# A change to a kernel

A Trainium2 kernel in raw Bass. Each change is traced through the code before it is run; then its result is given, and at the end why.

## The inputs

From the reference program:

~~~python
D_MODEL = 1024
BATCH = 1
SEQ = 256
DEPTH = 1
DEC_BATCH = 8
DEC_SEQ = 8
PAST_LEN = 2048
PAGE_SIZE = 128
W_LRU = D_MODEL
N_LRU_BLOCKS = 8
LRU_BLOCK = W_LRU // N_LRU_BLOCKS
CONV_WIDTH = 4
LRU_C = 8.0
RWKV_HEAD = 64
N_RWKV_HEADS = D_MODEL // RWKV_HEAD
W_RWKV = N_RWKV_HEADS * RWKV_HEAD
LORA_W = 64
LORA_A = 64
LORA_G = 160
RWKV_COLS = 3 * W_RWKV + LORA_W + LORA_A + LORA_G
GN_EPS = 64e-5
IN_COLS = 2 * W_LRU + RWKV_COLS + 2 * D_MODEL
N_GROUPS = 4
EXPERTS_PER_GROUP = 8
N_EXPERTS = N_GROUPS * EXPERTS_PER_GROUP
D_EXPERT = 256
TOP_K_INNER = 2
NORM_EPS = 1e-6
kernel_name = 'hawk_rwkv7_hier_moe_step'
~~~

The reference program's inputs, by name, type and shape:

~~~text
x_prompt: float32 [1, 256, 1024]
x_sample: float32 [8, 8, 1024]
state_conv: float32 [1, 8, 3, 1024]
state_lru: float32 [1, 8, 1024]
state_shift: float32 [1, 8, 3360]
state_wkv: float32 [1, 8, 16, 64, 64]
norm1: float32 [1, 1024]
w_in: float32 [1, 1024, 7456]
conv_w: float32 [1, 4, 1024]
conv_b: float32 [1, 1024]
lru_wx: float32 [1, 8, 128, 128]
lru_bx: float32 [1, 1024]
lru_wa: float32 [1, 8, 128, 128]
lru_ba: float32 [1, 1024]
lru_a_param: float32 [1, 1024]
rwkv_mu: float32 [1, 3360]
rwkv_w0: float32 [1, 1024]
rwkv_w2: float32 [1, 64, 1024]
rwkv_a0: float32 [1, 1024]
rwkv_a2: float32 [1, 64, 1024]
rwkv_g2: float32 [1, 160, 1024]
rwkv_k_k: float32 [1, 1024]
rwkv_k_a: float32 [1, 1024]
rwkv_r_k: float32 [1, 16, 64]
rwkv_ln_w: float32 [1, 1024]
rwkv_ln_b: float32 [1, 1024]
w_out: float32 [1, 1024, 1024]
norm2: float32 [1, 1024]
router_group: float32 [1, 1024, 4]
router_group_b: float32 [1, 4]
router_expert: float32 [1, 1024, 32]
router_expert_b: float32 [1, 32]
exp_gate: float32 [1, 32, 1024, 256]
exp_up: float32 [1, 32, 1024, 256]
exp_down: float32 [1, 32, 256, 1024]
final_norm: float32 [1024]
~~~

## The kernel

This version passes the check below. Parts that the changes do not touch are left out, as marked.

~~~python
from contextlib import ExitStack
import concourse.bass as bass
from concourse import mybir
F32 = mybir.dt.float32
I32 = mybir.dt.int32
U32 = mybir.dt.uint32
ALU = mybir.AluOpType
ACT = mybir.ActivationFunctionType
AX = mybir.AxisListType
P = 128
D = 1024
KC = D // P
NPROMPT = 256
NB, TB = 8, 8
NSAMPLE = NB * TB
N = NPROMPT + NSAMPLE
TILES = [(0, 128), (128, 128), (256, 64)]
HEAD = 64
PAIRS = 8
CH = 32
NCH = NPROMPT // CH
RWKV = 3 * D + 64 + 64 + 160
NMU = 27
# ... lines 24 to 26 left out
NG, NE_G, NE, DE = 4, 8, 32, 256
CAP = 64
NOV = (2 * N) // (CAP + 1)
ROWS = (NE + NOV) * CAP
COL = {"lx": 0, "ly": D, "r": 2 * D, "k": 3 * D, "v": 4 * D, "gl": 2 * D + RWKV, "gr": 3 * D + RWKV}
NEXT = ("zw", "r", "za", "k", "v", "ss", "lx")
TURN = [("ly", "a"), ("bon", "a"), ("zw", "a"), ("za", "a"), ("r", "a"), ("k", "a"), ("gx", "a"), ("v", "a"),
        ("ga", "a"), ("ss", "d"), ("gl", "a"), ("g", "d"), ("gr", "a"), ("mean", "d"), ("lx", "a"), ("var", "a")]
# ... lines 35 to 37 left out
        self.order, self.before = order, [x[1] for x in before]
# ... lines 39 to 45 left out
AHEAD = Products([(n, dict(TURN)[n]) for n in ("r", "zw", "za", "k", "v", "ss", "lx")], [])
FULL = Products(TURN, AHEAD.order)
LAST = Products([x for x in TURN if x[0] not in NEXT], AHEAD.order)
VEC = {"conv_w": 0, "conv_b": 32, "lru_bx": 40, "lru_ba": 48, "a_param": 56, "w0": 64, "a0": 72,
# ... lines 50 to 61 stand in the diff
    r = np.arange(P)[:, None]
    q = np.arange(P)[None, :]
    def put(name, a):
        c[:a.shape[0], CONST[name][0]:CONST[name][0] + a.shape[1]] = a
    put("ident", (r == q) * 1.0)
    put("blk", (r // HEAD == q // HEAD) * 1.0)
    put("blkmean", (r // HEAD == q // HEAD) / HEAD)
    same = r // CH == q // CH
    strict, incl = same & (r < q), same & (r <= q)
    put("maskp", np.concatenate([strict, incl, strict, incl], 1) * 1.0)
    r6, q6 = r[:64], q[:, :64]
    same6 = r6 // TB == q6 // TB
    put("masks", np.concatenate([same6 & (r6 < q6), same6 & (r6 <= q6)] * 2, 1) * 1.0)
    lev = []
    for k in range(5):
        m = 1 << k
        lev.append((r // (2 * m) == q // (2 * m)) & (r // m % 2 == 0) & (q // m % 2 == 1))
    put("lev", np.concatenate(lev, 1) * 1.0)
# ... lines 80 to 90 left out
    put("j9", np.tile(np.arange(NOV), (P, 1)))
    put("misc", np.tile([[-0.5 * E_M05, GN_EPS, EPS, 1.0]], (P, 1)))
    ids = (np.arange(P)[:, None] + P * np.arange(3)[None]).astype(np.float32)
    return c, ids
class Chain:
    def __init__(self, eng, sem, i=0, per=0, before=0):
        self.eng, self.sem, self.base, self.n = eng, sem, (i * per + before if per else 0), 0
    def go(self, ins):
        ins.then_inc(self.sem, 1)
        self.n += 1
    def wait(self):
        self.eng.wait_ge(self.sem, self.base + self.n)
    def step(self, ins):
        self.go(ins)
        self.wait()
# ... lines 106 to 108 left out
def hawk_rwkv7_moe(nc, a, o):
    ctx = ExitStack()
    with ctx:
# ... lines 112 to 114 left out
        def S(name):
            if name not in sems:
                sems[name] = ctx.enter_context(nc.semaphore("s_" + name))
            return sems[name]
        bank = [ctx.enter_context(nc.psum_tensor(f"bank{j}", [P, 512], F32)) for j in range(8)]
        consts = sb("consts_sb", [P, NCONST])
        def C(name):
            return consts[:, CONST[name][0]:CONST[name][1]]
        ident, blk = C("ident"), C("blk")
        lev = C("lev").rearrange("p (k t) -> p k t", k=5)
        misc = C("misc")
        vrows = sb("vrows", [P, P])
        murows = sb("murows", [NMU, P])
        vT = sb("vT", [P, P])
        muT = sb("muT", [P, NMU])
        half = sb("half", [P, 32])
        ls4 = sb("ls4", [P, 8])
        lst = sb("lst", [P, 3, 8])
        cvT = sb("cvT", [P, KC, 32])
        shT = sb("shT", [P, NMU, NB])
# ... lines 135 to 138 left out
        xt = scratch2[:, :].rearrange("p (t d) -> p t d", t=3)
        scratch = sb("scratch", [P, 4096])
        xn = scratch[:, 0:3 * D].rearrange("p (t d) -> p t d", t=3)
        strows = scratch[0:32, 3 * D:4 * D]
        scratch3 = sb("scratch3", [P, 4096])
        shrows, rowP = scratch3[0:NB, 0:RWKV], scratch3[0:9, 0:NMU * P]
        xnT = sb("xnT", [P, KC, N])
        merged = sb("merged", [P, KC, N])
        wall = sb("wall", [P, len(COL) * KC * P])
        wbuf = {n: wall[:, j * KC * P:(j + 1) * KC * P].rearrange("p (k c) -> p k c", k=KC) for j, n in enumerate(COL)}
# ... lines 149 to 160 left out
        pad3 = sb("pad3", [P, 355])
# ... lines 162 to 186 left out
        Sst = part(NCH + 1, P)
# ... lines 188 to 199 left out
        mflat = merged[:].rearrange("p k n -> p (k n)")
# ... lines 201 to 215 left out
        rw = sb("rw", [P, KC, NG + NE])
        rb = sb("rb", [NG + NE, 1])
        lgT = sb("lgT", [NG + NE, N])
        lg = sb("lg", [P, 3, NG + NE])
        r1 = sb("r1", [P, 3, 24])
        dg, cg, ohg = sb("dg", [P, 3, NG]), sb("cg", [P, 3, NG]), sb("ohg", [P, 3, NG])
        le, leg, cand = sb("le", [P, 3, NE_G, NG]), sb("leg", [P, 3, NE_G]), sb("cand", [P, 3, NE_G])
        oh = [sb("oh1", [P, 3, NE_G]), sb("oh2", [P, 3, NE_G])]
        OH = [sb("OH1", [P, 3, NG, NE_G]), sb("OH2", [P, 3, NG, NE_G])]
        Mk, slot = sb("Mk", [P, 3, NE]), sb("slot", [P, 3, NE])
        cnt, xe, incl, exb = (sb(n, [P, NE]) for n in ("cnt", "xe", "incl", "exb"))
        le9 = ams[0:1].rearrange("p a b -> p (a b)")[:, 0:NOV * NE].rearrange("p (j e) -> p j e", j=NOV)
# ... lines 228 to 230 left out
        ids = sb("ids_sb", [P, 3])
        zu = sb("zu", [P, 32])
        tabr = ams[0:NE + NOV].rearrange("p a b -> p (a b)")[:, 448:448 + CAP]
        idx = sb("idx", [CAP, NE + NOV], U32)
        idxo = sb("idxo", [CAP, 1], U32)
# ... lines 236 to 242 stand in the diff
        def tpbank(L, name):
            return bank[L.bank(name)][:, 0:N]
        def tp_ready(eng, L, i, name):
            eng.wait_ge(S("tp"), L.made(i, name))
# ... lines 247 to 249 left out
        def seq(ap, at, pad, a0, a1):
            return ap[:, at:at + NB * (pad + TB)].rearrange("p (b t) -> p b t", b=NB)[:, :, a0:a1]
        def s88(ap):
            return ap.rearrange("p (b t) -> p b t", b=NB)
# ... lines 254 to 293 stand in the diff
            def next_loads(i, p):
                if i is not None:
                    free(i, "lx")
                for n in ("r", "k", "v", "lx"):
                    src = w_in[:, :, bass.ds(p * P + COL[n], P)]
                    if i is None and n == "lx":
                        sp.wait_ge(S("pre_mm"), 3)
                    sp.dma_start(wbuf[n][:], src).then_inc(S("w_" + n), 16)
                for dst, src in small:
                    sp.dma_start(dst, src[:, bass.ds(p * P, P)]).then_inc(S("w2a2_in"), 16)
            def free(i, n):
                if isinstance(i, int) and i == 0:
                    sp.wait_ge(S("tp"), AHEAD.made(0, n))
                else:
                    sp.wait_ge(S("tp"), FULL.made(i + -1, n))
            def own_loads(i, first):
                for n in ["ly", "gl", "gr"]:
                    src = w_in[:, :, bass.ds(i * P + COL[n], P)]
                    if not first:
                        sp.wait_ge(S("tp"), FULL.made(i + -1, n))
                    sp.dma_start(wbuf[n][:], src).then_inc(S("w_" + n), 16)
                    if n == "ly":
# ... lines 316 to 320 left out
                for j, name in enumerate(("lru_wx", "lru_wa")):
                    src = a[name][0].rearrange("n d e -> d n e")[:, bass.ds(i, 1), :].rearrange("d n e -> d (n e)")
                    sp.dma_start(wxa[:, j, :], src).then_inc(S("wxa_in"), 16)
                for dst, src in lora:
                    src = src[:, bass.ds(i * P, P)]
# ... lines 326 to 331 stand in the diff
                next_loads(i, i + 1)
            own_loads(PAIRS - 1, False)
            for j, n in enumerate(COL):
                sp.wait_ge(S("tp"), FULL.made(PAIRS - 2, n) if n in NEXT else LAST.made(PAIRS - 1, n))
                sp.dma_start(wo[j], a["w_out"][0, j * P:j * P + P, :]).then_inc(S("w_" + n), 16)
            sp.wait_ge(S("merged"), PAIRS)
            sp.wait_ge(S("sout"), PAIRS)
            sp.dma_start(wo[7], a["w_out"][0, 7 * P:8 * P, :]).then_inc(S("wo_in"), 16)
            sp.dma_start(x1[:, 0:2, :], a["x_prompt"][0].rearrange("(t p) d -> p t d", p=P)).then_inc(S("x1_in"), 16)
            sp.dma_start(x1[0:64, 2, :], a["x_sample"].rearrange("b t d -> (b t) d")).then_inc(S("x1_in"), 16)
            sp.dma_start(norm2b, a["norm2"].broadcast_to([P, D])).then_inc(S("x1_in"), 16)
            def gu_src(name, e):
                return a[name][0].rearrange("e (p k) f -> p e (k f)", k=KC)[:, bass.ds(e, 1), :].rearrange("p e x -> p (e x)")
            def dn_src(e):
                return a["exp_down"][0].rearrange("e (j p) d -> p e j d", p=P)[:, bass.ds(e, 1)].rearrange("p e j d -> p (e j) d")
            def weights(j, e, sem, before=None):
                if before is not None:
                    sp.wait_ge(S("gu"), before)
                for g, name in enumerate(("exp_gate", "exp_up")):
# ... lines 351 to 371 left out
            sp.dma_start(fnb, a["final_norm"].rearrange("(a d) -> a d", a=1).broadcast_to([P, D])).then_inc(S("fn_in"), 16)
# ... lines 373 to 379 left out
        def _(pool):
            def pair(i, first):
# ... lines 382 to 402 left out
                for t in range(2):
                    nc.gpsimd.tensor_tensor(bex[:, t], tm[:, t, 1, None, :].broadcast_to([P, 4, P]),
                                            C("cm")[:, :, None].broadcast_to([P, 4, P]), ALU.mult).then_inc(S("bex"), 1)
# ... lines 406 to 409 left out
                for c in range(2):
                    pool.wait_ge(S("gtm"), i * 2 + (c + 1))
                    nc.gpsimd.tensor_tensor(gt[:, 4 * c:4 * c + 4], gt[:, 4 * c:4 * c + 4],
                                            ident[:, None, :].broadcast_to([P, 4, P]), ALU.add).then_inc(S("gt"), 1)
# ... lines 414 to 417 left out
            pool.wait_ge(S("z_tab"), 32)
            pool.wait_ge(S("rt_in"), 16 * 5)
            for t, (_, n) in enumerate(TILES):
                for q in range(2):
                    pool.indirect_dma_start(tab, bass.IndirectOffsetOnAxis(ap=slotu[0:n, q, t:t + 1], axis=0),
                                            ids[0:n, t:t + 1], None).then_inc(S("tab"), 16)
            pool.wait_ge(S("tab"), 96)
            pool.dma_start(tabr, tab.rearrange("(e s) o -> e (s o)", s=CAP)).then_inc(S("tabr"), 16)
# ... lines 426 to 438 left out
            def carry(cell):
                nc.gpsimd.tensor_tensor(ovf[0:1, cell:cell + 1], misc[0:1, 0:1], misc[0:1, 0:1], ALU.add).then_inc(S("o_idx"), 1)
            n_ov = pool.value_load(ovi[0:1, NOV:NOV + 1], min_val=0, max_val=NOV)
            with pool.If(n_ov > 0):
                with pool.Fori(0, NOV) as j:
# ... lines 444 to 449 left out
                pool.wait_ge(S("y_out0"), 16 * NE + 32 * NOV)
            pool.wait_ge(S("fin0"), 1)
            for t, (_, n) in enumerate(TILES):
                for q in range(2):
                    pool.indirect_dma_start(ya[q][0:n, t, :], None, ybuf,
                                            bass.IndirectOffsetOnAxis(ap=slotu[0:n, q, t:t + 1], axis=0))\
                        .then_inc(S(f"ya{t}"), 16)
# ... lines 457 to 472 stand in the diff
                pe.wait_ge(S("xn"), t + 1)
                if j >= 2:
                    pe.wait_ge(S("xnT"), j - 1)
                for c in range(4):
                    d = (4 * (j % 2) + c) * P
# ... lines 478 to 488 stand in the diff
                    L, i = (AHEAD, 0) if isinstance(i, int) and i == 0 else (FULL, i + -1)
                    j += len(L.names)
                if j >= 0:
                    e, n = L.taken(i, j)
# ... lines 493 to 499 stand in the diff
            def single(L, i, name, lhsT, rhs):
                room(L, i, name)
                mm(tpbank(L, name), lhsT, rhs, start=True, stop=True).then_inc(S("tp"), 1)
# ... lines 503 to 508 left out
            def ss(L, i, p):
                pe.wait_ge(S("kk2"), p + 1)
                single(L, i, "ss", blk, kk2[:])
            def turn(i, first, last):
                L = LAST if last else FULL
                proj(L, i, "ly", i)
# ... lines 515 to 532 left out
                for t in (0, 2, 1):
                    t0, n = TILES[t]
# ... lines 535 to 647 left out
                for c in range(1, NCH):
# ... lines 649 to 652 left out
                    mm(bank[7 if t == 0 else 3][:, 128 * (c % 4):128 * (c % 4) + 128], gt[:, c, :], Sst[:, c, :], start=False,
                       stop=True, skip_group_check=True).then_inc(S("st_ps"), 1)
                    q = mm(bank[4][:, CH * c:CH * c + CH], Sst[:, c, :], rs[:, 1, CH * c:CH * c + CH], start=False,
                           stop=True, skip_group_check=True)
                    for k in ((c - 1,) if c < NCH - 1 else (c - 1, c)):
                        gr = mm(tpbank(L, "gr"), wbuf["gr"][:, k, :], xnT[:, k, :], start=(k == 0), stop=(k == KC - 1))
# ... lines 659 to 661 left out
                sample(NB - 1, i).then_inc(S("sm_ps"), 1)
                def lx(k0, k1):
                    for k in range(k0, k1):
                        q = mm(tpbank(L, "lx"), wbuf["lx"][:, k, :], xnT[:, k, :], start=(k == 0), stop=(k == KC - 1))
# ... lines 666 to 672 stand in the diff
                single(L, i, "mean", C("blkmean"), yT[:])
                tr(bank[6][0:64, 128:256], ysm[:, 0].rearrange("p b t -> p (b t)"), ident).then_inc(S("u_ps"), 1)
                if not last:
                    lx(KC // 2, KC - 1)
                pe.wait_ge(S("uex"), i + 1)
                pe.wait_ge(S("vex"), i + 1)
                if not last:
                    lx(KC - 1, KC).then_inc(S("tp"), 1)
# ... lines 681 to 686 left out
                single(L, i, "var", C("blkmean"), yc2[:])
                pe.wait_ge(S("state"), i * NCH + NCH)
                pe.wait_ge(S("supd"), i + 1)
                tr(bank[5][:, 0:128], Sst[:, NCH, :], ident)
# ... lines 691 to 699 left out
            proj(AHEAD, 0, "r", 0)
            zw(AHEAD, 0, 0)
            za(AHEAD, 0)
            proj(AHEAD, 0, "k", 0)
            proj(AHEAD, 0, "v", 0)
            ss(AHEAD, 0, 0)
            proj(AHEAD, 0, "lx", 0)
            turn(0, True, False)
            with pe.Fori(1, PAIRS - 1) as i:
                turn(i, False, False)
            turn(PAIRS - 1, False, True)
            def out(t):
# ... lines 712 to 718 stand in the diff
                        b = ob[2 * t + h][0:n] if t < 2 else ob[4][64 * h:64 * h + 64]
                        q = mm(b, merged[:, k, t0:t0 + n], wo[k][:, 512 * h:512 * h + 512], start=(k == 0), stop=(k == KC - 1))
                q.then_inc(S("wo_ps"), 1)
            def x2(t):
                n = TILES[t][1]
                pe.wait_ge(S("xn2"), t + 1)
                for j in range(2):
                    if t:
                        pe.wait_ge(S("xn2T"), 2 * t + j - 1)
                    for c in range(4):
                        d = (4 * j + c) * P
                        q = tr(bank[0 if j else 7][:, c * P:c * P + n], xn2[0:n, t, d:d + P], ident[0:n, 0:n])
                    q.then_inc(S("x2T_ps"), 1)
            ob = [bank[j] for j in (0, 3, 4, 6, 2)]
            pe.wait_ge(S("sout"), PAIRS)
            out(0)
            for c in range(KC):
                q = tr(bank[1 if c < 4 else 5][0:36, 128 * (c % 4):128 * (c % 4) + 128], lastL[:, c, :], ident)
# ... lines 737 to 742 left out
            pe.wait_ge(S("rt_in"), 16 * 5)
# ... lines 744 to 769 left out
            tr(bank[1][0:CAP, 0:NE + NOV], tabr, ident[0:NE + NOV, 0:NE + NOV]).then_inc(S("idx_ps"), 1)
# ... lines 771 to 786 left out
            def experts(i, first, last):
                for j in range(4):
# ... lines 789 to 805 left out
                    tr(bank[4][:, 0:128], hh, ident).then_inc(S("hT_ps"), 1)
# ... lines 807 to 818 left out
            n_ov = pe.value_load(ovi[0:1, NOV:NOV + 1], min_val=0, max_val=NOV)
            with pe.If(n_ov > 0):
                with pe.Fori(0, NOV) as j:
                    pe.wait_ge(S("xg0"), j * 16 + 16 * (NE // 4 + 1))
                    pe.wait_ge(S("ye"), j + NE)
                    mm(bank[5][:, 0:128], ident, ident, start=True, stop=True)
# ... lines 825 to 827 left out
                    mm(bank[5][:, 0:128], ident, ident, start=True, stop=True)
                    GU(bank[2], xgT[:, 0], wgu[0]).then_inc(S("gu"), 1)
                    pe.wait_ge(S("h"), j + (NE + 1))
                    tr(bank[4][:, 0:128], hh, ident).then_inc(S("hT_ps"), 1)
                    pe.wait_ge(S("hT"), j + (NE + 1))
                    mm(bank[5][:, 0:128], ident, ident, start=True, stop=True)
                    DN(bank[6], wdn[0]).then_inc(S("dn"), 1)
# ... lines 835 to 844 stand in the diff
                A(rowst[0:n, 3 + t:4 + t], rowst[0:n, t:t + 1], ACT.Sqrt, bias=misc[0:n, 2:3], scale=1.0 / D).then_inc(S("rms"), 1)
            act.wait_ge(S("vecc"), 1)
            A(lst[:, 0, :], vT[:, VEC["a_param"]:VEC["a_param"] + 8], ACT.Abs).then_inc(S("lsa"), 1)
            act.wait_ge(S("lsa"), 1)
            A(lst[:, 1, :], lst[:, 0, :], ACT.Exp, scale=-1.0).then_inc(S("lsa"), 1)
            act.wait_ge(S("lsa"), 2)
# ... lines 851 to 857 stand in the diff
            A(lw[0:64, 0, :], lw[0:64, 0, :], ACT.Tanh)
            A(lw[:, 1, :], lw[:, 1, :], ACT.Tanh, scale=0.5)
            A(lw[0:32, 2, :], lw[0:32, 2, :], ACT.Tanh, scale=0.5).then_inc(S("lwt"), 1)
# ... lines 861 to 863 left out
                A(seq(buf, pad + 256, pad, pad, pad + TB), s88(tpbank(L, name)[:, 256:N]), ACT.Copy).then_inc(S("taken_a"), 1)
            def evac_mix(L, i, p, n):
                act.wait_ge(S("mixed"), p * 3 + (1 + "rkv".index(n)))
# ... lines 867 to 872 stand in the diff
                    act.wait_ge(S("ops"), i + 1)
                A(dec[:], tw[:], ACT.Exp, bias=misc[:, 0:1], scale=-0.5 * E_M05).then_inc(S("dec"), 1)
            def rate(L, i, p):
                tp_ready(act, L, i, "za")
                A(ta[:], tpbank(L, "za"), ACT.Tanh, bias=half[:, bass.ds(p + 8, 1)], scale=0.5).then_inc(S("taken_a"), 1)
# ... lines 878 to 880 left out
            def turn(i, first, last):
# ... lines 882 to 884 left out
                tp_ready(act, L, i, "ly")
                A(ysq[:], tpbank(L, "ly"), ACT.Square)
                A(ysb[:], tpbank(L, "ly"), ACT.Copy).then_inc(S("taken_a"), 1)
                tp_ready(act, L, i, "bon")
                A(kk2[:], tpbank(L, "bon"), ACT.Copy).then_inc(S("taken_a"), 1)
                for j, t in enumerate((0, 2, 1)):
# ... lines 891 to 918 left out
                A(tgx[:], tpbank(L, "gx"), ACT.Tanh, bias=half[:, bass.ds(i + 16, 1)], scale=0.5).then_inc(S("taken_a"), 1)
# ... lines 920 to 923 left out
                A(tga[:], tpbank(L, "ga"), ACT.Tanh, bias=half[:, bass.ds(i + 24, 1)], scale=0.5).then_inc(S("taken_a"), 1)
# ... lines 925 to 929 left out
                A(tgl[:], tpbank(L, "gl"), ACT.Tanh, scale=0.5).then_inc(S("taken_a"), 1)
# ... lines 931 to 953 left out
                A(gns[:], tpbank(L, "var"), ACT.Sqrt, bias=misc[:, 1:2]).then_inc(S("taken_a"), 1)
# ... lines 955 to 979 left out
            def root(t, k, ready):
# ... lines 981 to 984 left out
                A(rowst[0:n, 3 + t:4 + t], rowst[0:n, t:t + 1], ACT.Sqrt, bias=misc[0:n, 2:3], scale=1.0 / D).then_inc(S("rms"), 1)
            def cols(t):
                t0, n = TILES[t]
# ... lines 988 to 991 left out
                act.dma_start(xn2d[t0:t0 + n, :], xn2[0:n, t, :]).then_inc(S("xn2d"), 16)
# ... lines 993 to 997 left out
            for dst, src in ((o["conv_p"][0, 0], rowL[0:3, :]), (o["conv_s"][0].rearrange("b j d -> (b j) d"), rowL[3:27, :]),
                             (o["lru_p"][0], rowL[27:28, :]), (o["lru_s"][0], rowL[28:36, :])):
                act.dma_start(dst, src).then_inc(S("rows_out"), 16)
# ... lines 1001 to 1003 left out
            A(xn2[0:64, 2, 512:1024], bank[2][64:128, :], ACT.Copy).then_inc(S("half"), 1)
# ... lines 1005 to 1008 left out
            A(lgT[:], bank[4][0:NG + NE, 0:N], ACT.Identity, bias=rb[:, 0:1]).then_inc(S("lgT"), 1)
# ... lines 1010 to 1014 left out
            for dst, src in ((o["shift_p"][0], rowP[0:1, 0:RWKV]), (o["shift_s"][0], rowP[1:9, 0:RWKV])):
                act.dma_start(dst, src).then_inc(S("shift_out"), 16)
# ... lines 1017 to 1025 left out
            def xcols(b):
                A(xgT[:, b], bank[b][:].rearrange("p (k s) -> p k s", k=KC), ACT.Copy).then_inc(S("gT"), 1)
# ... lines 1028 to 1053 left out
            with act.If(n_ov > 0):
                with act.Fori(0, NOV) as j:
                    act.wait_ge(S("gT_ps"), j + (NE + 1))
                    A(xgT[:, 0], bank[0][:].rearrange("p (k s) -> p k s", k=KC), ACT.Copy).then_inc(S("gT"), 1)
# ... lines 1058 to 1063 left out
                act.wait_ge(S("y_out0"), 16 * NE + 32 * NOV)
# ... lines 1065 to 1067 left out
            act.wait_ge(S("wkv_out"), 48 * PAIRS)
        @block.vector
        def _(dve):
            TT, TS, STT, CP = nc.vector.tensor_tensor, nc.vector.tensor_scalar, nc.vector.scalar_tensor_tensor, nc.vector.tensor_copy
            MS = nc.vector.memset
            MUL, ADD, SUB, MAX, MIN = ALU.mult, ALU.add, ALU.subtract, ALU.max, ALU.min
            MS(murows[:], 0.0).then_inc(S("zeroed"), 1)
            for n in "rkv":
# ... lines 1076 to 1105 stand in the diff
            def mix(ch, buf, w, chunk, out, fin=None):
                cc = chunk if not isinstance(chunk, int) else chunk
                ch.go(CP(seq(buf, 257, 1, 0, 1)[0:w].rearrange("p b t -> p t b"), shT[0:w, bass.ds(cc, 1), :]))
                ch.go(CP(lastP[0:w, bass.ds(cc, 1), 0:1], buf[0:w, None, 256:257]))
                ch.step(CP(lastP[0:w, bass.ds(cc, 1), 1:9], seq(buf, 257, 1, 8, 9)[0:w].rearrange("p b t -> p t b")))
                ch.step(TT(dif[0:w, :], buf[0:w, 0:328], buf[0:w, 1:329], SUB))
                m = muT[0:w, bass.ds(cc, 1)]
                ch.go(STT(out[:, 0:256], dif[0:w, 0:256], m, buf[0:w, 1:257], MUL, ADD))
# ... lines 1114 to 1119 left out
            for j, (n, w) in enumerate((("r", 128), ("k", 128), ("v", 32))):
                dve.wait_ge(S("pre_c"), j + 1)
                mix(ch, pad1[n], w, 24 + j, lw[0:w, j, :])
            for j in range(3):
                q = CP(rowst[:, 9 + j:10 + j], misc[:, 3:4])
                q.then_inc(S("mixed" if j else "pre_mix"), 1)
            CP(rowst[:, 8:9], misc[:, 3:4]).then_inc(S("mixed"), 1)
            dve.wait_ge(S("lwt"), 1)
            ch.go(TS(lw[:, 1, :], lw[:, 1, :], 0.5, 0.5, MUL, ADD))
            TS(lw[0:32, 2, :], lw[0:32, 2, :], 0.5, 0.5, MUL, ADD).then_inc(S("lw"), 1)
# ... lines 1130 to 1133 left out
            def key(ch, p):
# ... lines 1135 to 1142 left out
            def rates(ch, L, i, p):
# ... lines 1144 to 1147 left out
                STT(rkk[:], rm[:], vcol("r_k", p), kp[:], MUL, MUL).then_inc(S("rkk"), 1)
# ... lines 1149 to 1151 left out
            def norm2(L, i):
                tp_ready(dve, L, i, "ss")
                TS(nrm[:], tpbank(L, "ss"), 1e-24, None, MAX).then_inc(S("taken_d"), 1)
# ... lines 1155 to 1163 left out
            def lru_end(L, i, p):
# ... lines 1165 to 1167 left out
                ch.go(CP(lastL[:, bass.ds(p, 1), 27:36], hbuf[:, None, 255:N:TB]))
                step(STT(lruo[:], tu[:], 0.25, hbuf[:], MUL, MUL))
                taken(dve, L, i, "gl")
                step(STT(lruo[:], tgl[:], 1.0, lruo[:], ADD, MUL))
                assert ch.n == DVE_LRU, ch.n
            def gn_end(L, i, p):
                ch = Chain(dve, S("dve_tail"), p, DVE_TAIL)
                step = ch.step
                dve.wait_ge(S("dve_lru"), p * DVE_LRU + DVE_LRU)
                taken(dve, L, i, "var")
                step(nc.vector.reciprocal(gns[:], gns[:]))
                step(TT(yc[:], yc[:], gns[:], MUL))
# ... lines 1180 to 1185 stand in the diff
                L = LAST if last else FULL
                L0, i0 = (AHEAD, 0) if first else (FULL, i + -1)
                ch = Chain(dve, S("dve_chain"), i, DVE_PER, DVE_AHEAD)
                go, step = ch.go, ch.step
                ch.wait()
                for u in range(4):
                    dve.wait_ge(S("big"), i * 5 + (u + 1 + (u > 0)))
                    TT(am[:, u, :], bank[2 + u][:], C("maskp"), MUL).then_inc(S("am"), 1)
                    if u == 0:
                        dve.wait_ge(S("big"), i * 5 + 2)
                        go(TT(ams[:, 0, :], bank[6][0:64, 0:256], C("masks")[0:64, :], MUL))
                        TT(ams[:, 1, :], bank[7][0:64, 0:256], C("masks")[0:64, :], MUL).then_inc(S("am"), 1)
                dve.wait_ge(S("am"), i * 5 + 5)
                go(TT(Yp[:], am[:, :, 0:128], lev[:, 0, None, :].broadcast_to([P, 4, P]), MUL))
                step(TT(Ys[:], ams[:, :, 0:64], lev[0:64, 0, None, 0:64].broadcast_to([64, 2, 64]), MUL))
                go(TT(Yp[:], Yp[:], ident[:, None, :].broadcast_to([P, 4, P]), ADD))
                TT(Ys[:], Ys[:], ident[0:64, None, 0:64].broadcast_to([64, 2, 64]), ADD).then_inc(S("y1"), 1)
# ... lines 1203 to 1261 left out
                TS(lm[:], lm[:], 1e-34, None, MAX).then_inc(S("m2"), 1)
# ... lines 1263 to 1268 left out
                for c in range(2):
                    dve.wait_ge(S("gt_ps"), i * 2 + (c + 1))
                    TT(gt[:, 4 * c:4 * c + 4], bank[2 if c else 5][:].rearrange("p (c k) -> p c k", c=4),
                       blk[:, None, :].broadcast_to([P, 4, P]), MUL).then_inc(S("gtm"), 1)
# ... lines 1273 to 1290 left out
                for h in range(2):
                    q = TT(uex[:, h].rearrange("p (b v) -> p b v", b=NB), usb[:, h, None, :].broadcast_to([64, NB, HEAD]),
                           C("bm")[0:64, :, None].broadcast_to([64, NB, HEAD]), MUL)
                    if h == 0:
                        go(q)
# ... lines 1296 to 1302 left out
                step(MS(lm[:, 0:1], 1.0))
                step(STT(tgx[:], tgx[:], 0.5, lm[:], MUL, MUL))
                step(TT(fix[:], la[:, 256:N:TB], cvT[:, bass.ds(i, 1), 24:32].rearrange("p o b -> p (o b)"), MUL))
                go(TT(tgx[:, 256:N:TB], tgx[:, 256:N:TB], fix[:], ADD))
                step(MS(la[:, 256:N:TB], 0.0))
                dve.wait_ge(S("su"), i + 1)
                step(TT(s1T[:], s0T[:], bank[6][:].rearrange("p (b v) -> p b v", b=NB), ADD))
                TT(s1T[:], s1T[:], Dc[:, 256 + TB - 1:N:TB, None].broadcast_to([P, NB, 64]), MUL).then_inc(S("supd"), 1)
                if not last:
# ... lines 1312 to 1318 stand in the diff
            mixed(ch, AHEAD, 0, 0, "k", km)
            key(ch, 0)
            rates(ch, AHEAD, 0, 0)
            mixed(ch, AHEAD, 0, 0, "v", vm)
            scaled(ch)
            norm2(AHEAD, 0)
# ... lines 1325 to 1328 left out
            with dve.Fori(1, PAIRS - 1) as i:
                turn(i, False, False)
            turn(PAIRS - 1, False, True)
            lru_end(LAST, PAIRS - 1, PAIRS - 1)
            gn_end(LAST, PAIRS - 1, PAIRS - 1)
            ch = Chain(dve, S("dve_rt"))
            go, step = ch.go, ch.step
# ... lines 1336 to 1344 left out
            for t, (_, n) in enumerate(TILES):
                dve.wait_ge(S("wo_ps"), t + 1)
                if t == 2:
                    dve.wait_ge(S("half"), 1)
                for h in range(2):
                    c = slice(512 * h, 512 * h + 512)
                    src = ob[2 * t + h][0:n, :] if t < 2 else (ob[4][0:64, :], xn2[0:64, 2, 512:1024])[h]
                    q = TT(x1[0:n, t, c], x1[0:n, t, c], src, ADD)
                q.then_inc(S("x1r"), 1)
                dve.wait_ge(S("rms"), 4 + t)
# ... lines 1355 to 1368 left out
            TT(dg[:], lg[:, :, 0:NG], col(0).broadcast_to([P, 3, NG]), SUB).then_inc(S("dexp"), 1)
# ... lines 1370 to 1416 left out
            CP(ovi[:, 0:NOV + 1], ovf[:, 0:NOV + 1]).then_inc(S("ov"), 1)
            dve.wait_ge(S("idx_ps"), 1)
            CP(idx[:], bank[1][0:CAP, 0:NE + NOV]).then_inc(S("idx"), 1)
            def outputs(i, j, first):
# ... lines 1421 to 1423 left out
                CP(ye[:, j % 2, :], bank[6 + j % 2][:]).then_inc(S("ye"), 1)
# ... lines 1425 to 1442 left out
            with dve.If(n_ov > 0):
                with dve.Fori(0, NOV) as j:
# ... lines 1445 to 1450 left out
                    CP(ye[:, 0, :], bank[6][:]).then_inc(S("ye"), 1)
            CP(rowst[:, 9:10], misc[:, 3:4]).then_inc(S("fin0"), 1)
# ... lines 1453 to 1457 left out
            for t in range(3):
                combine(t)
                if t:
                    dve.wait_ge(S("rms"), 6 + t)
                    dve.wait_ge(S("fn_in"), 16)
                    scale(t - 1, fnb, "y_fin")
            dve.wait_ge(S("rms"), 9)
# ... lines 1465 to 1472 left out
def kernel(**inputs):
# ... lines 1474 to 1479 left out
    consts, ids = make_consts()
    given = {name: _np.ascontiguousarray(inputs[name]) for name in _INS}
    given["consts"], given["ids"] = consts, ids
    for name, x in given.items():
        arrays[f"in_{name}"] = x
        ins[name] = nc.dram_tensor(f"in_{name}", x.shape, _mybir.dt.from_np(x.dtype), kind="ExternalInput").ap()
# ... lines 1486 to 1490 left out
~~~

## The check

Each version is built for the chip and then run in the instruction-level simulator with its race detector on. The run must end, and the outputs must be finite and agree with the reference within bounds. A version can fail by a data race, a semaphore race, a deadlock, NaN or inf, wrong values, a read of memory that it has not written, or a refusal by the build. The simulator fills memory that was never written with NaN and refuses most reads of bytes that still belong to an earlier tile.

## Change 1, to the kernel above

~~~diff
--- before.py
+++ after.py
@@ -50,12 +50,13 @@
        "k_k": 80, "k_a": 88, "r_k": 96, "ln_w": 104, "ln_b": 112, "norm1": 120}
 CONST = {}
 _at = 0
-for _n, _w in (("ident", 128), ("blk", 128), ("blkmean", 128), ("maskp", 512), ("masks", 256), ("lev", 5 * 128),
+for _n, _w in (("ident", 128), ("misc", 4), ("blk", 128), ("blkmean", 128), ("maskp", 512), ("masks", 256), ("lev", 5 * 128),
                ("m0", N), ("m1", N), ("tri", 128), ("ones", 128), ("bm", 8), ("cm", 4), ("e64", 32), ("g4", 4), ("g8", 8),
-               ("j9", NOV), ("misc", 4)):
+               ("j9", NOV)):
     CONST[_n] = (_at, _at + _w)
     _at += _w
 NCONST = _at
+NFIRST = CONST["blk"][0]
 def make_consts():
     import numpy as np
     c = np.zeros((P, NCONST), np.float32)
@@ -236,7 +237,7 @@
         xn2d = nc.dram_tensor("xn2d", (N, D), F32, kind="Internal").ap()
         tab = nc.dram_tensor("tab", (ROWS, 1), F32, kind="Internal").ap()
         ybuf = nc.dram_tensor("ybuf", (ROWS, D), F32, kind="Internal").ap()
-        zrow = Sst[0:64, 0:8, :].rearrange("p a b -> p (a b)")
+        zrow = mflat[0:64, 0:D]
         block = ctx.enter_context(nc.Block())
         def vcol(name, i, j=0):
             return vT[:, bass.ds(i + (VEC[name] + j), 1)]
@@ -254,40 +255,16 @@
         w_in = a["w_in"][0].rearrange("(k p) n -> p k n", p=P)
         @block.sync
         def _(sp):
-            sp.dma_start(xt[:, 0:2, :], a["x_prompt"][0].rearrange("(t p) d -> p t d", p=P)).then_inc(S("x_in"), 16)
+            for t in range(2):
+                sp.dma_start(xt[:, t, :], a["x_prompt"][0, t * P:t * P + P, :]).then_inc(S("x_in"), 16)
             sp.dma_start(xt[0:64, 2, :], a["x_sample"].rearrange("b t d -> (b t) d")).then_inc(S("x_in"), 16)
-            sp.dma_start(consts[:], a["consts"]).then_inc(S("const_in"), 16)
-            for name, key in (("conv_w", "conv_w"), ("conv_b", "conv_b"), ("lru_bx", "lru_bx"), ("lru_ba", "lru_ba"),
-                              ("a_param", "lru_a_param"), ("w0", "rwkv_w0"), ("a0", "rwkv_a0"), ("k_k", "rwkv_k_k"),
-                              ("k_a", "rwkv_k_a"), ("r_k", "rwkv_r_k"), ("ln_w", "rwkv_ln_w"), ("ln_b", "rwkv_ln_b"),
-                              ("norm1", "norm1")):
-                src, n = a[key], 8
-                if key == "conv_w":
-                    src, n = src.rearrange("o j (c p) -> (o j c) p", p=P), 32
-                elif key == "rwkv_r_k":
-                    src = src.rearrange("o (c h) k -> (o c) (h k)", h=2)
-                else:
-                    src = src.rearrange("o (c p) -> (o c) p", p=P)
-                sp.dma_start(vrows[VEC[name]:VEC[name] + n, :], src).then_inc(S("vec_in"), 16)
-            sp.dma_start(strows[0:24, :], a["state_conv"].rearrange("o b j d -> (o b j) d")).then_inc(S("vec_in"), 16)
-            sp.dma_start(strows[24:32, :], a["state_lru"][0]).then_inc(S("vec_in"), 16)
-            sp.dma_start(shrows, a["state_shift"][0]).then_inc(S("vec_in"), 16)
-            sp.wait_ge(S("zeroed"), 1)
-            sp.dma_start(murows[0:26, :], a["rwkv_mu"][0, 0:26 * P].rearrange("(c p) -> c p", p=P)).then_inc(S("vec_in"), 16)
-            sp.dma_start(murows[26:27, 0:32], a["rwkv_mu"][:, 26 * P:RWKV]).then_inc(S("vec_in"), 16)
-            sp.dma_start(ids[:], a["ids"]).then_inc(S("rt_in"), 16)
-            sp.dma_start(rw[:, :, 0:NG], a["router_group"][0].rearrange("(k p) g -> p k g", p=P)).then_inc(S("rt_in"), 16)
-            sp.dma_start(rw[:, :, NG:], a["router_expert"][0].rearrange("(k p) g -> p k g", p=P)).then_inc(S("rt_in"), 16)
-            sp.dma_start(rb[0:NG, :], a["router_group_b"].rearrange("o g -> g o")).then_inc(S("rt_in"), 16)
-            sp.dma_start(rb[NG:, :], a["router_expert_b"].rearrange("o g -> g o")).then_inc(S("rt_in"), 16)
-            sp.wait_ge(S("zrow"), 1)
-            sp.dma_start(tab[0:NE * CAP, :].rearrange("(p c) o -> p (c o)", p=P), zu[:, 0:NE * CAP // P]).then_inc(S("z_tab"), 16)
-            sp.dma_start(tab[NE * CAP:ROWS, :].rearrange("(p c) o -> p (c o)", p=CAP), zu[0:CAP, 0:NOV]).then_inc(S("z_tab"), 16)
-            for j in range(NOV):
-                sp.dma_start(ybuf[(NE + j) * CAP:(NE + j + 1) * CAP, :], zrow).then_inc(S("z_out"), 16)
-            sp.dma_start(wbuf["lx"][:], w_in[:, :, 5 * D:5 * D + 128]).then_inc(S("w_pre"), 16)
-            sp.dma_start(wbuf["ly"][:], w_in[:, :, 5 * D + 128:5 * D + 256]).then_inc(S("w_pre"), 16)
-            sp.dma_start(wbuf["gl"][:, :, 0:32], w_in[:, :, 5 * D + 256:5 * D + 288]).then_inc(S("w_pre"), 16)
+            sp.dma_start(shrows, a["state_shift"][0]).then_inc(S("st_in"), 16)
+            sp.dma_start(strows[0:24, :], a["state_conv"].rearrange("o b j d -> (o b j) d")).then_inc(S("st_in"), 16)
+            sp.dma_start(strows[24:32, :], a["state_lru"][0]).then_inc(S("st_in"), 16)
+            sp.dma_start(wbuf["lx"][:], w_in[:, :, 5 * D:5 * D + 128]).then_inc(S("w_lx"), 16)
+            sp.dma_start(wbuf["ly"][:], w_in[:, :, 5 * D + 128:5 * D + 256]).then_inc(S("w_ly"), 16)
+            sp.dma_start(wbuf["gl"][:, :, 0:32], w_in[:, :, 5 * D + 256:5 * D + 288]).then_inc(S("w_gl"), 16)
+            sp.dma_start(consts[:, NFIRST:], a["consts"][:, NFIRST:]).then_inc(S("const_in"), 16)
             small = ((w2a2[0:64, :], a["rwkv_w2"][0]), (w2a2[64:128, :], a["rwkv_a2"][0]))
             lora = ((g2a[:], a["rwkv_g2"][0, 0:128]), (g2b[:], a["rwkv_g2"][0, 128:160]))
             heads = a["state_wkv"][0].rearrange("b (q h) v k -> h v b q k", h=2)
@@ -326,6 +303,16 @@
                     sp.dma_start(dst, src).then_inc(S("g2_in"), 16)
             next_loads(None, 0)
             own_loads(0, True)
+            sp.dma_start(ids[:], a["ids"]).then_inc(S("rt_in"), 16)
+            sp.dma_start(rw[:, :, 0:NG], a["router_group"][0].rearrange("(k p) g -> p k g", p=P)).then_inc(S("rt_in"), 16)
+            sp.dma_start(rw[:, :, NG:], a["router_expert"][0].rearrange("(k p) g -> p k g", p=P)).then_inc(S("rt_in"), 16)
+            sp.dma_start(rb[0:NG, :], a["router_group_b"].rearrange("o g -> g o")).then_inc(S("rt_in"), 16)
+            sp.dma_start(rb[NG:, :], a["router_expert_b"].rearrange("o g -> g o")).then_inc(S("rt_in"), 16)
+            sp.wait_ge(S("zeroed"), 2)
+            sp.dma_start(tab[0:NE * CAP, :].rearrange("(p c) o -> p (c o)", p=P), zu[:, 0:NE * CAP // P]).then_inc(S("z_tab"), 16)
+            sp.dma_start(tab[NE * CAP:ROWS, :].rearrange("(p c) o -> p (c o)", p=CAP), zu[0:CAP, 0:NOV]).then_inc(S("z_tab"), 16)
+            for j in range(NOV):
+                sp.dma_start(ybuf[(NE + j) * CAP:(NE + j + 1) * CAP, :], zrow).then_inc(S("z_out"), 16)
             next_loads(0, 1)
             with sp.Fori(1, PAIRS - 1) as i:
                 own_loads(i, False)
@@ -457,16 +444,16 @@
         @block.tensor
         def _(pe):
             mm, tr = nc.tensor.matmul, nc.tensor.transpose
-            pe.wait_ge(S("const_in"), 16)
-            pe.wait_ge(S("vec_in"), 16 * 18)
-            tr(bank[0][:, 0:128], vrows[:], ident)
-            tr(bank[0][:, 128:128 + NMU], murows[:], ident[0:NMU, 0:NMU])
+            pe.wait_ge(S("first_in"), 16)
+            pe.wait_ge(S("vec_in"), 16 * 13)
+            tr(bank[0][:, 0:128], vrows[:], ident).then_inc(S("vecT"), 1)
+            pe.wait_ge(S("st_in"), 16 * 5)
+            for c in range(KC):
+                tr(bank[2][:, 32 * c:32 * c + 32], strows[:, c * P:c * P + P], ident[0:32, 0:32])
             for c in range(NMU):
                 w = min(P, RWKV - c * P)
                 tr(bank[1][0:w, 8 * c:8 * c + 8], shrows[:, c * P:c * P + w], ident[0:8, 0:8])
-            for c in range(KC):
-                q = tr(bank[2][:, 32 * c:32 * c + 32], strows[:, c * P:c * P + P], ident[0:32, 0:32])
-            q.then_inc(S("vecT"), 1)
+            tr(bank[2][:, 256:256 + NMU], murows[:], ident[0:NMU, 0:NMU]).then_inc(S("vecT"), 1)
             for j in range(6):
                 t, (_, n) = j // 2, TILES[j // 2]
                 b = bank[3 + j % 2]
@@ -478,11 +465,12 @@
                     q = tr(b[:, c * P:c * P + n], xn[0:n, t, d:d + P], ident[0:n, 0:n])
                 q.then_inc(S("xT_ps"), 1)
             pe.wait_ge(S("xnT"), 6)
-            pe.wait_ge(S("w_pre"), 48)
             for j, (n, w) in enumerate((("lx", 128), ("ly", 128), ("gl", 32))):
+                pe.wait_ge(S("w_" + n), 16)
                 for k in range(KC):
                     q = mm(bank[5 + j][0:w, 0:N], wbuf[n][:, k, 0:w], xnT[:, k, :], start=(k == 0), stop=(k == KC - 1))
                 q.then_inc(S("pre_mm"), 1)
+            pe.wait_ge(S("const_in"), 16)
             def room(L, i, name):
                 j = L.names.index(name) - 2
                 if j < 0 and L is not AHEAD:
@@ -493,7 +481,7 @@
                     pe.wait_ge(S("taken_" + e), n)
             def proj(L, i, name, p):
                 room(L, i, name)
-                pe.wait_ge(S("w_" + name), p * 16 + 16)
+                pe.wait_ge(S("w_" + name), p * 16 + (32 if name in ("lx", "ly", "gl") else 16))
                 for k in range(KC):
                     q = mm(tpbank(L, name), wbuf[name][:, k, :], xnT[:, k, :], start=(k == 0), stop=(k == KC - 1))
                 q.then_inc(S("tp"), 1)
@@ -666,7 +654,7 @@
                     return q
                 if not last:
                     room(L, i, "lx")
-                    pe.wait_ge(S("w_lx"), i * 16 + 32)
+                    pe.wait_ge(S("w_lx"), i * 16 + 48)
                     lx(0, KC // 2)
                 pe.wait_ge(S("ysm"), i + 1)
                 pe.wait_ge(S("yT"), i + 1)
@@ -712,7 +700,11 @@
                 t0, n = TILES[t]
                 for k in range(KC):
                     if t == 0:
-                        pe.wait_ge(S("w_" + list(COL)[k]) if k < 7 else S("wo_in"), 16 * PAIRS + 16 if k < 7 else 16)
+                        if k == 7:
+                            pe.wait_ge(S("wo_in"), 16)
+                        else:
+                            n_in = PAIRS + (2 if list(COL)[k] in ("lx", "ly", "gl") else 1)
+                            pe.wait_ge(S("w_" + list(COL)[k]), 16 * n_in)
                         if k >= KC - 2:
                             pe.wait_ge(S("merged"), k + 1)
                     for h in range(2):
@@ -835,10 +827,26 @@
         @block.scalar
         def _(act):
             A = nc.scalar.activation
+            act.dma_start(consts[:, 0:NFIRST], a["consts"][:, 0:NFIRST]).then_inc(S("first_in"), 16)
+            for name, key in (("norm1", "norm1"), ("conv_w", "conv_w"), ("conv_b", "conv_b"), ("lru_bx", "lru_bx"),
+                              ("lru_ba", "lru_ba"), ("a_param", "lru_a_param"), ("w0", "rwkv_w0"), ("a0", "rwkv_a0"),
+                              ("k_k", "rwkv_k_k"), ("k_a", "rwkv_k_a"), ("r_k", "rwkv_r_k"), ("ln_w", "rwkv_ln_w"),
+                              ("ln_b", "rwkv_ln_b")):
+                src, n = a[key], 8
+                if key == "conv_w":
+                    src, n = src.rearrange("o j (c p) -> (o j c) p", p=P), 32
+                elif key == "rwkv_r_k":
+                    src = src.rearrange("o (c h) k -> (o c) (h k)", h=2)
+                else:
+                    src = src.rearrange("o (c p) -> (o c) p", p=P)
+                act.dma_start(vrows[VEC[name]:VEC[name] + n, :], src).then_inc(S("vec_in"), 16)
+            act.wait_ge(S("zeroed"), 1)
+            act.dma_start(murows[0:26, :], a["rwkv_mu"][0, 0:26 * P].rearrange("(c p) -> c p", p=P)).then_inc(S("st_in"), 16)
+            act.dma_start(murows[26:27, 0:32], a["rwkv_mu"][:, 26 * P:RWKV]).then_inc(S("st_in"), 16)
             for t, (_, n) in enumerate(TILES):
-                act.wait_ge(S("x_in"), 32)
+                act.wait_ge(S("x_in"), 48)
                 if t == 0:
-                    act.wait_ge(S("const_in"), 16)
+                    act.wait_ge(S("first_in"), 16)
                 A(xn[0:n, t, :], xt[0:n, t, :], ACT.Square, accum_out=rowst[0:n, t:t + 1]).then_inc(S("sumsq"), 1)
             act.wait_ge(S("sumsq"), 3)
             for t, (_, n) in enumerate(TILES):
@@ -851,7 +859,7 @@
             A(lst[:, 2, :], lst[:, 1, :], ACT.Ln, bias=misc[:, 3:4]).then_inc(S("lsa"), 1)
             for j, (n, w) in enumerate((("r", 128), ("k", 128), ("v", 32))):
                 act.wait_ge(S("pre_mm"), j + 1)
-                act.wait_ge(S("padz"), 1)
+                act.wait_ge(S("zeroed"), 3)
                 A(pad1[n][0:w, 1:257], bank[5 + j][0:w, 0:256], ACT.Copy)
                 A(seq(pad1[n], 257, 1, 1, 9)[0:w], s88(bank[5 + j][0:w, 256:N]), ACT.Copy).then_inc(S("pre_c"), 1)
             act.wait_ge(S("pre_mix"), 1)
@@ -867,6 +875,8 @@
                 evac_pad(L, i, n, pad1[n], 1)
             def decay(L, i, p):
                 tp_ready(act, L, i, "zw")
+                if L is AHEAD:
+                    act.wait_ge(S("dve_pre"), 11)
                 A(tw[:], tpbank(L, "zw"), ACT.Tanh, bias=half[:, bass.ds(p, 1)], scale=0.5).then_inc(S("taken_a"), 1)
                 taken(act, L, i, "zw")
                 if L is not AHEAD:
@@ -1076,30 +1086,29 @@
                 MS(pad1[n][:, 0:1], 0.0)
             MS(wsh[:, 0:1], 0.0)
             MS(zu[:], 0.0)
-            MS(zrow, 0.0).then_inc(S("zrow"), 1)
-            MS(pad3[:, 0:3], 0.0).then_inc(S("padz"), 1)
+            MS(zrow, 0.0).then_inc(S("zeroed"), 1)
+            MS(pad3[:, 0:3], 0.0).then_inc(S("zeroed"), 1)
             ch = Chain(dve, S("dve_pre"))
+            dve.wait_ge(S("vecT"), 1)
+            CP(vT[:], bank[0][:, 0:128]).then_inc(S("vecc"), 1)
             for t, (_, n) in enumerate(TILES):
-                dve.wait_ge(S("rms"), 3)
+                dve.wait_ge(S("rms"), t + 1)
                 ch.step(nc.vector.reciprocal(rowst[0:n, 6 + t:7 + t], rowst[0:n, 3 + t:4 + t]))
                 TS(xn[0:n, t, :], xt[0:n, t, :], rowst[0:n, 6 + t:7 + t], None, MUL).then_inc(S("xn"), 1)
-            dve.wait_ge(S("vecT"), 1)
-            ch.go(CP(vT[:], bank[0][:, 0:128]))
-            ch.go(CP(muT[:], bank[0][:, 128:128 + NMU]))
-            ch.go(CP(shT[:, 0:26, :], bank[1][:, 0:208].rearrange("p (c b) -> p c b", b=8)))
-            ch.go(CP(shT[0:32, 26, :], bank[1][0:32, 208:216]))
-            CP(cvT[:], bank[2][:, 0:256].rearrange("p (c b) -> p c b", b=32)).then_inc(S("vecc"), 1)
             dve.wait_ge(S("vecc"), 1)
-            for j, n in enumerate(("w0", "a0", "lru_bx", "lru_ba")):
-                ch.go(TS(half[:, 8 * j:8 * j + 8], vT[:, VEC[n]:VEC[n] + 8], 0.5, None, MUL))
             for j in range(6):
                 t, (t0, n) = j // 2, TILES[j // 2]
                 dve.wait_ge(S("xT_ps"), j + 1)
-                for c in range(4):
-                    k = 4 * (j % 2) + c
-                    q = TS(xnT[:, k, t0:t0 + n], bank[3 + j % 2][:, c * P:c * P + n], vT[:, VEC["norm1"] + k:VEC["norm1"] + k + 1],
-                           None, MUL)
-                q.then_inc(S("xnT"), 1)
+                k = 4 * (j % 2)
+                TT(xnT[:, k:k + 4, t0:t0 + n], bank[3 + j % 2][:].rearrange("p (c t) -> p c t", c=4)[:, :, 0:n],
+                   vT[:, VEC["norm1"] + k:VEC["norm1"] + k + 4, None].broadcast_to([P, 4, n]), MUL).then_inc(S("xnT"), 1)
+            dve.wait_ge(S("vecT"), 2)
+            ch.go(CP(shT[:, 0:26, :], bank[1][:, 0:208].rearrange("p (c b) -> p c b", b=8)))
+            ch.go(CP(shT[0:32, 26, :], bank[1][0:32, 208:216]))
+            ch.go(CP(cvT[:], bank[2][:, 0:256].rearrange("p (c b) -> p c b", b=32)))
+            for j, n in enumerate(("w0", "a0", "lru_bx", "lru_ba")):
+                ch.go(TS(half[:, 8 * j:8 * j + 8], vT[:, VEC[n]:VEC[n] + 8], 0.5, None, MUL))
+            ch.step(CP(muT[:], bank[2][:, 256:256 + NMU]))
             dve.wait_ge(S("lsa"), 3)
             ch.step(STT(lst[:, 0, :], vT[:, VEC["a_param"]:VEC["a_param"] + 8], 0.0, lst[:, 2, :], MIN, SUB))
             ch.go(TS(ls4[:], lst[:, 0, :], 4.0, None, MUL))
@@ -1180,6 +1189,7 @@
                 step(TS(yc[:], yc[:], vcol("ln_w", p), vcol("ln_b", p), MUL, ADD))
                 step(TT(yc[:], yc[:], bon[:], ADD))
                 step(STT(yc[:], gg[:], 0.5, yc[:], MUL, MUL))
+                dve.wait_ge(S("z_out"), 16 * NOV)
                 TT(merged[:, bass.ds(p, 1), :], yc[:, None, :], lruo[:, None, :], ADD).then_inc(S("merged"), 1)
                 assert ch.n == DVE_TAIL, ch.n
             def turn(i, first, last):
@@ -1312,7 +1322,7 @@
                     dve.wait_ge(S("supd"), i + 1)
                     totals(ch)
                 assert last or ch.n == DVE_PER, ch.n
-            dve.wait_ge(S("z_out"), 16 * NOV)
+            dve.wait_ge(S("const_in"), 16)
             ch = Chain(dve, S("dve_chain"))
             mixed(ch, AHEAD, 0, 0, "r", rm)
             decays(ch, 0)
~~~

### Trace

1. The hunks in order:
 - CONST: `misc` moves up behind `ident`, and `NFIRST` = 132.
 - `zrow` moves from `Sst` to `mflat[0:64, 0:D]`, which is `merged`.
 - SP: `x_in` gets three DMAs and `st_in` three. The pre-weights count on `w_lx`, `w_ly`, `w_gl`. `const_in` covers columns 132 onward.
 - SP: the router loads, `tab` and `ybuf` fills move behind `own_loads(0, True)`.
 - PE: `first_in`, `vec_in` 208, `vecT` twice, `st_in` 80. The mu transpose goes to bank 2, and `const_in` is waited later.
 - PE: thresholds of `proj`, in-turn `lx` and `out`.
 - ACT: issues the first constants, 13 vectors and `murows`. It waits `x_in` 48, `zeroed` 3 and, in `decay`, `dve_pre` 11.
 - DVE: `zeroed` counts to 3, the order of evacuations changes, and `xnT` is one TT per half tile. `z_out` is waited in `gn_end`, `const_in` before the chain.

2. Constants. `ident` is 0:128 and `misc` 128:132, so the ACT DMA writes 0:132 and the SP DMA 132:NCONST, disjoint and complete. `put` goes by name. PE waits `first_in` before `ident`; ACT waits it at t == 0, before `misc[0:n, 2:3]` as bias. DVE reads `misc[:, 3:4]` after `rms`, which follows that ACT wait. PE takes `blk` only after `const_in` 16. DVE waits `const_in` before the first `mixed(ch, AHEAD, ...)`; its earlier printed operations read `muT`, `vT`, `shT`, `lw` and `misc` only. Pool's `ident` product waits on `gtm`, from DVE beyond that wait; the waits ahead of its `cm` products are in left-out lines. Closed for the printed lines, but for those `cm` products.

3. Counts of the initial loads. The vector list has 13 names, 12*8 + 32 = 128 rows, so 208 is exact. `st_in` has shrows, two strows and two murows: 5*16 = 80. Both `murows` DMAs follow `zeroed` >= 1, whose increment is on the memset of `murows`, so columns 32:128 of row 26 are zeros. `x_in` is 3*16 = 48, and the waits are full totals. The Trainium skill's page on DMA engines asks for the full increment because an intermediate value says nothing of which bytes landed; each wait here is for all DMAs in flight.

4. `zeroed`. One engine makes the increments: murows 1, zrow 2, pad3 3. The memsets of `pad1`, `wsh` and `zu` stand before the second. SP reads `zu` and `zrow` after 2; ACT writes pads after 3. VectorE is a strict FIFO, so the level names one memset. Closed.

5. Weight semaphores. `w_lx` reaches 16 by the pre-load, and PE waits 16 on each before its matmuls. Could the second `lx` load be in flight at that wait? `next_loads(None, 0)` puts `sp.wait_ge(S("pre_mm"), 3)` before it, and the `ly` and `gl` loads come later on SP. `pre_mm` 3 follows all three PE waits. Afterwards:
 - pair 0 stands at 32 and `proj` waits 0*16 + 32;
 - pair 4 for `ly`: 1 + 5 loads = 96 = 4*16 + 32;
 - in turn i, `lx` of pair i+1: 1 + i + 2 loads = i*16 + 48. At i = 6 that is 144, pre plus 8 pairs;
 - output weights: 1 + 8 + 1 = 10 = PAIRS + 2 for the three, 9 for the other four.
 The wait of `gl` is in left-out lines; `proj` names it in its tuple, which fits.

6. Bank 0. PE transposes vrows there and signals `vecT` 1; DVE copies `vT`, signalling `vecc`. PE goes on in banks 2 and 1, never 0, so no collision. The next writer of bank 0 follows `xnT` 6, which DVE raises after the copy.

7. Banks 1 and 2. DVE now copies `shT`, `cvT` and `muT` after all six `xnT` increments. Does PE write bank 1 or 2 before those reads? After `xnT` 6 PE writes banks 5, 6, 7, then `proj(AHEAD, 0, "r", 0)`. `room` gives j = -2 for index 0 under AHEAD and waits for nothing; `const_in` and `w_r` come from SP without a DVE dependence. So "r" would race with the `shT` read if its product bank were 1. The body of `bank(name)` is in left-out lines. The main stage uses banks 2 to 7, so products use 0 and 1, two deep, and "r" has one of them. The diff takes `muT` out of bank 0 while its read moves late, which fits "r" in bank 0, but that is no proof.

8. The second product `zw` takes the other bank. It multiplies `lw`, whose last write carries `S("lw")`, after the `shT` copies in DVE order. The helper's wait is left out, but `lw` cannot be consumed without it. A bank 1 use by "zw" is therefore ordered. Bank 2 is next written in the turn, after `lw`. Only the placement of "r" stays open.

9. DVE chain. The three reciprocals give `dve_pre` 3, the two `shT` copies and `cvT` give 6, four `half` writes 10, and the `muT` step 11 with a wait. ACT `decay` reads `half` after `dve_pre` >= 11, so all four `half` writes are done; `rate` comes later on ACT. `mix` reads `muT` and `shT` after the step. `vT` is read after `vecc` 1 by both DVE and ACT.

10. `rms` >= t + 1: ACT's Sqrt for tile t raises the count in order, and all follow `sumsq` 3, so the Square's write of `xn` is finished before DVE overwrites it. The reciprocal is a step, so the scalar read is fresh.

11. New TT. Output `xnT[:, k:k+4, t0:t0+n]` is [128, 4, n]; input 0 is the bank viewed [128, 4, 128] cut to n; input 1 is `vT` at norm1 + k broadcast to [128, 4, n]. For t = 2, n = 64, it reads the columns c*128 to c*128 + 64 that PE wrote. One PSUM input and one SBUF input, fp32, is allowed. At j = 2 PE waits `xnT` 1 before reusing bank 3; closed.

12. `strows` and `shrows` lie in scratch and scratch3. PE still reads both before the first `xT_ps`, and DVE's printed writes before `vecT` 2 touch only `xn`, columns 0:3072 of scratch, apart from strows at 3072.

13. `zrow` in `merged`. The first write into `merged` is in `gn_end`, behind `z_out` >= 144, and NOV = 640 // 65 = 9 gives 9*16 = 144. The wait adds no chain increment, so the DVE_TAIL assert is unaffected. Did `Sst` need the zeros? They covered 64 of 128 partitions only, and the printed state matmuls start at c = 1. Left-out lines may carve `mflat`; nothing printed uses it early.

14. Deadlock. SP waits `pre_mm` 3 with constants, x, states and pre-weights already issued; PE's chain needs ACT and DVE only. The fills need `zeroed` 2, long met, and come before `next_loads(0, 1)`, so DVE's `z_out` wait is met without a DVE-dependent SP wait in front. Router loads are issued before anyone waits `rt_in` 80, and `z_tab` still gets 32.

15. Weighing. Every printed count matches and every new operand has a writer ordered before it. The riskiest new access is the late DVE read of banks 1 and 2. `lw` orders it against "zw", and it is safe against "r" provided that product sits in bank 0, which the unseen line decides. A race there would be the first failure; the forecast is a pass.

Verdict before the run: it passes the check (chance of passing: 80 in 100).

### Result

The version passed the check. It also gave the right result on a Trainium2 chip.

## Why change 1 passed

A near version failed with a data race:

~~~text
PsumBankConflict: PSUM bank conflict (core 0): PE WRITE(bank0) and the earlier DVE READ(bank0) both use PSUM bank 0, partitions 0-31, and nothing orders them: the earlier instruction is DVE instruction #9 and engine PE is only synchronized with DVE instructions through #1.
Prior Instruction I-3229 : DVE TensorCopy wait:S[s_vecT]>=1 out=[dt.float32@vT_set:[[128, 128], [1, 128]]] in=[dt.float32@bank0_set:[[512, 128], [1, 128]]]  update:S[s_vecc]++1
[cut]
~~~

From that version to this one:

~~~diff
--- before.py
+++ after.py
@@ -454,5 +454,5 @@
                 w = min(P, RWKV - c * P)
                 tr(bank[1][0:w, 8 * c:8 * c + 8], shrows[:, c * P:c * P + w], ident[0:8, 0:8])
-            tr(bank[0][:, 128:128 + NMU], murows[:], ident[0:NMU, 0:NMU]).then_inc(S("vecT"), 1)
+            tr(bank[2][:, 256:256 + NMU], murows[:], ident[0:NMU, 0:NMU]).then_inc(S("vecT"), 1)
             for j in range(6):
                 t, (_, n) = j // 2, TILES[j // 2]
@@ -1109,5 +1109,5 @@
             for j, n in enumerate(("w0", "a0", "lru_bx", "lru_ba")):
                 ch.go(TS(half[:, 8 * j:8 * j + 8], vT[:, VEC[n]:VEC[n] + 8], 0.5, None, MUL))
-            ch.step(CP(muT[:], bank[0][:, 128:128 + NMU]))
+            ch.step(CP(muT[:], bank[2][:, 256:256 + NMU]))
             dve.wait_ge(S("lsa"), 3)
             ch.step(STT(lst[:, 0, :], vT[:, VEC["a_param"]:VEC["a_param"] + 8], 0.0, lst[:, 2, :], MIN, SUB))
~~~

The easiest place to break is PSUM bank 0. After `tr(bank[0][:, 0:128], vrows[:], ident).then_inc(S("vecT"), 1)`, DVE may start `CP(vT[:], bank[0][:, 0:128])` while PE goes on with the state transposes, and none of these waits for `vecc`. The line that keeps it right is `tr(bank[2][:, 256:256 + NMU], murows[:], ident[0:NMU, 0:NMU])`: with it, the state and mu transposes that follow, up to PE's first wait on `xn`, use banks 2 and 1 only. The printed `xnT` wait then puts the `vT` copy before the products.

The near version wrote the mu transpose to `bank[0][:, 128:128 + NMU]`. The message names the DVE TensorCopy of bank 0 that waits `s_vecT` >= 1, and says PE is synchronized with DVE only through #1. Counting DVE's eight memsets makes the `vT` copy #9 and the `murows` memset #1, which PE reaches through `zeroed`, the mu DMA and `st_in`. The PE write is then the mu transpose: it is the only write of bank 0 in the printed code between the `st_in` wait and PE's first `xn` wait, which would synchronize it with DVE beyond #9. The columns are disjoint, but the rule in the PSUM page is bank × quadrant, not address, and the message applies the same: "bank 0, partitions 0-31". This version passed in the simulator and separately gave the right result on a chip; the near version on a chip is not run.

The trace in hindsight. The forecast was right. Step 6 decided it: "PE goes on in banks 2 and 1, never 0" is the property the near version lacked. Step 12 is false in "DVE's printed writes before `vecT` 2 touch only `xn`": `vT`, `rowst`, `xnT` and the memset targets are written there too; none is `strows` or `shrows`. Step 2 is false in the same way in "read `muT`, `vT`, `shT`, `lw` and `misc` only": DVE's earlier printed operations also read `xt`, `rowst`, `lst`, the pads and PSUM banks, though no `consts` column from 132 on. Step 14 is false in "without a DVE-dependent SP wait in front": SP's waits for `pre_mm` 3 (through `xnT` 6) and `zeroed` 2 stand before the fills and depend on DVE. Both need only DVE work that comes before its `z_out` wait, so there is still no cycle. Steps 7 and 15 rested on the left-out body of `bank(name)`. The passing run settles that the "r" product met no late DVE read in the checker, not which bank it uses. Step 7 tied the move out of bank 0 to the late `muT` read; the message names the early `vT` copy instead. Steps 5 and 8 also leaned on left-out waits, for `gl` and `lw`. The other counts (208, 80, 144, 11) recount correctly.

To carry over. When an early semaphore increment lets VectorE read a PSUM bank sooner, check that each later TensorE write before TensorE's next wait that covers that read goes to another bank or quadrant; disjoint columns do not help.
